# A change to a kernel

A Trainium2 kernel in Tile. Each change is traced through the code before it is run; then its result is given, and at the end why.

## The inputs

From the reference program:

~~~python
D_MODEL = 1024
BATCH = 1
SEQ = 512
DEPTH = 1
CHUNK = 128
A_GROUPS = 8
A_WIDTH = 1024
A_GROUP_DIM = A_WIDTH // A_GROUPS
N_HEADS = 8
N_KV_HEADS = 2
HEAD_DIM = 128
IDX_HEADS = 8
IDX_DIM = 64
TOPK_MAX = 256
Q_BLOCK = 128
ROPE_THETA = 500000.0
ROT_DIM = HEAD_DIM // 4
IDX_ROT_DIM = IDX_DIM // 4
D_FF = -(-8 * D_MODEL // (3 * 256)) * 256
EPS = 1e-6
NEG_INF = -1e30
IN_SIZES = (A_WIDTH, A_WIDTH, N_HEADS * HEAD_DIM, N_KV_HEADS * HEAD_DIM,
            N_KV_HEADS * HEAD_DIM, IDX_HEADS * IDX_DIM, IDX_DIM, IDX_HEADS,
            D_MODEL, D_MODEL)
IN_COLS = sum(IN_SIZES)
kernel_name = "hybrid_gated_gmlp_dsa_block"
_drawn_inputs = setup_inputs
def setup_inputs(seed: int = 0) -> dict:
    key = jax.random.key(seed)
    ks = jax.random.split(key, 24)
    f32 = jnp.float32
    nrm = lambda k_, shape, scale: jax.random.normal(k_, shape, f32) * scale
    d = D_MODEL
    x = jax.random.normal(ks[0], (BATCH, SEQ, d), f32)
    c = jax.random.normal(ks[1], (BATCH, d), f32)
    offset = jax.random.randint(ks[2], (BATCH, 1), 0, 1024, dtype=jnp.int32)
    positions = offset + jnp.arange(SEQ, dtype=jnp.int32)[None, :]
    return {
        "x": x,
        "c": c,
        "positions": positions,
        "w_ada": nrm(ks[3], (DEPTH, d, 6 * d), 0.5 * d ** -0.5),
        "b_ada": nrm(ks[4], (DEPTH, 6 * d), 0.02),
        "norm1_g": 1.0 + nrm(ks[5], (DEPTH, d), 0.02),
        "w_in": nrm(ks[6], (DEPTH, d, IN_COLS), d ** -0.5),
        "gmlp_ln_g": 1.0 + nrm(ks[7], (DEPTH, A_WIDTH), 0.02),
        "gmlp_ln_b": nrm(ks[8], (DEPTH, A_WIDTH), 0.02),
        "gmlp_w_s": nrm(ks[9], (DEPTH, A_GROUPS, CHUNK, CHUNK), 0.5 * CHUNK ** -0.5),
        "gmlp_b_s": 1.0 + nrm(ks[10], (DEPTH, A_GROUPS, CHUNK), 0.02),
        "idx_k_ln_g": 1.0 + nrm(ks[11], (DEPTH, IDX_DIM), 0.02),
        "idx_k_ln_b": nrm(ks[12], (DEPTH, IDX_DIM), 0.02),
        "w_proj_a": nrm(ks[13], (DEPTH, A_WIDTH, d), A_WIDTH ** -0.5),
        "w_proj_b": nrm(ks[14], (DEPTH, N_HEADS * HEAD_DIM, d), (N_HEADS * HEAD_DIM) ** -0.5),
        "w_out": nrm(ks[15], (DEPTH, d, d), d ** -0.5),
        "norm2_g": 1.0 + nrm(ks[16], (DEPTH, d), 0.02),
        "w_ffn_in": nrm(ks[17], (DEPTH, d, 2 * D_FF), d ** -0.5),
        "w_ffn_out": nrm(ks[18], (DEPTH, D_FF, d), D_FF ** -0.5),
        "final_norm_g": 1.0 + nrm(ks[19], (d,), 0.02),
    }
def setup_inputs(seed=0):
    import zlib
    import numpy as np
    out = dict(_drawn_inputs(seed))
    spreads = {}
    factors = {'b_ada': 2.858,
     'norm1_g': 8.0,
     'gmlp_ln_g': 8.0,
     'gmlp_ln_b': 8.0,
     'gmlp_b_s': 8.0,
     'idx_k_ln_g': 8.0,
     'idx_k_ln_b': 8.0,
     'norm2_g': 8.0,
     'final_norm_g': 2.837}
    for name, (base, spread) in spreads.items():
        noise = np.random.default_rng([zlib.crc32(name.encode()), seed]).standard_normal(out[name].shape)
        drawn = base * np.exp(spread * noise) if base else spread * noise
        out[name] = __import__('jax').numpy.asarray(drawn.astype(out[name].dtype))
    for name, factor in factors.items():
        out[name] = (out[name] * factor).astype(out[name].dtype)
    return out
~~~

## The kernel

This version passes the check below. Parts that the changes do not touch are left out, as marked.

~~~python
import math
from collections import deque
from contextlib import ExitStack
import concourse.bass as bass
import concourse.tile as tile
from concourse import mybir
from concourse._compat import with_exitstack
F32 = mybir.dt.float32
F32R = mybir.dt.float32r
I32 = mybir.dt.int32
AF = mybir.ActivationFunctionType
OP = mybir.AluOpType
AX = mybir.AxisListType
S = 512
D = 1024
# ... lines 16 to 24 left out
def _plan():
# ... lines 26 to 30 left out
    return {
        "w_in": [(k, 1, ((3072, 256), (2048, 512))) for k in range(8)]
# ... lines 33 to 45 left out
def block_kernel(ctx: ExitStack, tc: tile.TileContext, x, x_t, w_in,
# ... lines 47 to 49 left out
    T, V, A, P, SY = nc.tensor, nc.vector, nc.scalar, nc.gpsimd, nc.sync
    ctx.enter_context(tc.manual_schedule())
    tiny = ctx.enter_context(tc.tile_pool(name="tiny", bufs=1))
    base = ctx.enter_context(tc.tile_pool(name="base", bufs=1))
    psum = ctx.enter_context(tc.tile_pool(name="psum", bufs=1, space=bass.MemoryType.PSUM))
# ... lines 55 to 58 left out
        at, o = {}, 0
# ... lines 60 to 64 left out
    w_in, w_ffn_in, w_ffn_out = (packed(*a) for a in ((w_in, "w_in"), (w_ffn_in, "w_ffn_in"), (w_ffn_out, "w_ffn_out")))
    w_pa, w_pb, w_o = (packed(*a) for a in ((w_proj_a, "w_proj_a"), (w_proj_b, "w_proj_b"), (w_out, "w_out")))
    HOME = {f"S2_{k}": 192 * (1 - k % 2) for k in range(8)} | {"E2": 0, "E3": 192, "E4": 0, "E7": 192, "E1": 0}
    def at_line(pool, tag, dims, dt, name, off=0):
# ... lines 69 to 71 left out
        o = (off - HOME.get(tag, 0)) % 256 // 4
# ... lines 73 to 91 left out
    def add_w(src, kts, c0, n, lo=None, where=None):
        stream.append(dict(kind="w", src=src, kts=kts, c0=c0, n=n, lo=lo or V, where=where))
        wseq.append(len(stream) - 1)
        return len(stream) - 1
    def add_m(dma, fn, early=False, mid=True, deep=1):
        stream.append(dict(kind="m", fn=fn, dma=dma, early=early, mid=not early and mid, deep=deep))
        return len(stream) - 1
    def issue(i):
        e = stream[i]
        if e["kind"] == "m" and e["early"]:
            k = mrot[0]
            mrot[0] += 1
            raw = s2pair(k % 8, F32).rearrange("p a n -> p (a n)")
        elif i in last_raw:
            raw = last_raw[i]()
        elif e["kind"] == "m" and e["mid"]:
            k = e["mid"]
            raw = (vmid if k == "L" else mid).tile([128, 1024], F32, name="mraw", tag=k, bufs=1)
        else:
            raw = base.tile([128, 1024], F32, name="raw", tag="raw", bufs=RAWB)
        e["raw"] = raw
        if e["kind"] == "m":
            e["dma"](raw)
            return
        k0, nk, n = e["kts"][0], len(e["kts"]), e["n"]
        e["view"] = lambda t: t[:, :nk * n].rearrange("p (j n) -> p j n", j=nk)
        SY.dma_start(raw[:, :nk * n], e["src"](k0, nk, e["c0"] if isinstance(e["c0"], tuple) else ((e["c0"], n),)))
        if i in W1[2:7]:
            load_xt(W1.index(i) + 1)
# ... lines 121 to 140 left out
    def ensure(upto):
        upto = min(upto, len(stream) - 1, st["limit"] - 1)
        while True:
            for i in range(st["prep"], min(st["prep"] + 16, len(stream), st["limit"])):
                if "raw" in stream[i]:
                    continue
                if room(i):
                    issue(i)
# ... lines 149 to 154 left out
    def room(i):
# ... lines 156 to 161 left out
        if e["kind"] == "m" and e["mid"]:
            return len(pend) <= e["deep"] or e["mid"] in ("L", "k_hi") and len(pend) == 2 and pend[0]["kind"] != pend[1]["kind"]
        return sum(p["kind"] == "w" or not (p["early"] or p["mid"]) for p in pend) < RAWB
    def get(i, ahead=2):
        k = wseq.index(i)
        asked[0] += 1
        flush_rows(1)
        ensure(wseq[min(k + ahead, len(wseq) - 1)])
        return chunk[i]
# ... lines 171 to 178 left out
    mid = mid_stack.enter_context(tc.tile_pool(name="mid", bufs=1))
# ... lines 180 to 188 left out
    base.tile([128, 16], F32, name="fill")
    def s2pair(k, dt=F32R, name="s2"):
        return at_line(base, f"S2_{k}", (2, S), dt, f"{name}{k}")
    G1 = tiny.tile([128, 2, 8], F32, name="G1")
# ... lines 193 to 199 left out
    def flush_rows(age):
        while part_sum and part_sum[0][0] + age <= asked[0]:
            part_sum.pop(0)[1]()
    def mod_row(s, kt):
# ... lines 204 to 208 left out
        scale, init = ((1.0, bsh1), (n1c[:, k], bsc1), (1.0, bsh2), (n2c[:, k], bsc2), (1.0, bg1), (1.0, bg2))[s]
        whole = s > 1 or kt
        parts = [slice(0, D)] if whole else [slice(0, 512), slice(512, D)]
        sums = [init[:, k], o] if whole else [init[:, k], half_sum[:, s:s + 1], o]
        def dma(raw):
            for c in list(parts):
                SY.dma_start(raw[:, c], w_shsc[s * D + kt * 128:s * D + (kt + 1) * 128, c])
        def fn(raw, n=2):
            for c in [parts.pop(0) for _ in range(min(n, len(parts)))]:
                V.tensor_tensor_reduce(out=raw[:, c], in0=raw[:, c], in1=(csb if s > 1 else pc)[:, c], scale=scale,
                                       scalar=sums.pop(0), op0=OP.mult, op1=OP.add, accum_out=sums[0])
        return dma, fn
    def gate_out(g):
        V.transpose(gturn, gcol)
        rows = grow[g].rearrange("o (k b j) -> (o k) b j", b=4, j=32)
        for b in range(4):
            SY.dma_start(rows[:, b], gturn[32 * b + 8 * g:32 * b + 8 * g + 8])
    def gate_in(g):
        SY.dma_start(gate_b[1 + g], grow[g][0].partition_broadcast(128))
    gacc = dram.tile([128, D], F32, name="gacc")
    def gate1_row(kt):
        def dma(raw):
            SY.dma_start(raw, w_shsc[4 * D + kt * 128:4 * D + (kt + 1) * 128])
        def add(raw):
            if kt:
                P.dma_start(gacc, raw, accum_op=OP.add)
            else:
                P.dma_start(gacc, raw)
            if kt == 7:
                t0 = tick[0]
                for k, fn in ((2, lambda: gate_fold(64)), (4, lambda: gate_fold(32)), (6, gate_load), (8, gate_sum),
                              (8, lambda: gate_out(0)), (11, lambda: gate_in(0))):
                    sec_done.append((t0 + k, fn))
        def fn(raw):
            A.activation(raw, raw, AF.Copy, scale=ccol[:, kt:kt + 1])
            part_sum.append((asked[0], lambda: add(raw)))
        return dma, fn
    def gate_fold(n):
        P.dma_start(gacc[:n], gacc[n:2 * n], max_dma_last_dim=4096, accum_op=OP.add)
    def gate_load():
        gt.append(base.tile([128, 8, 32], F32, name="gt", tag="acc", bufs=2))
        for q in range(4):
            SY.dma_start(gt[0][32 * q:32 * q + 32], gacc[:32].rearrange("i (k q j) -> q i k j", q=4, j=32)[q])
    def gate_sum():
        t = base.tile([128, 8, 32], F32, name="gt", tag="acc", bufs=2)
        V.transpose(t.rearrange("p k j -> p (k j)"), gt[0].rearrange("p k j -> p (k j)"))
        V.tensor_reduce(gcol[:, 0:8], t, op=OP.add, axis=AX.X)
        V.tensor_add(gcol[:, 0:8], gcol[:, 0:8], bg1)
    def group(src, c0, n=256, K=8, mods=None, pool=False, where=None, nm=1, mraw="A2", deep=1):
        ids = []
        for k0 in range(0, K, 4):
            ids.append(add_w(src, list(range(k0, min(K, k0 + 4))), c0, n,
                             P if pool == 2 or pool and k0 % 8 == 0 else V, where.pop(0) if where else None))
            for _ in range(nm if isinstance(nm, int) else nm[k0 // 4]):
                m = next(mods, None) if mods is not None else None
                if m is not None:
                    add_m(*m, mid=mods is mm_ and (mraw.pop(0) if isinstance(mraw, list) else mraw), deep=deep)
        return ids
    W1M, W1 = [], []
    mods1 = [iter([mod_row(0, kt), mod_row(1, kt)]) for kt in range(8)]
    for c in "00w11w22w33w44w55w66w77w":
        if c == "w":
            W1.append(add_w(w_in, [len(W1)], ((3072, 256), (2048, 512)), 768, "later"))
        else:
            W1M.append(add_m(*next(mods1[int(c)]), True))
    W_Q = [group(w_in, 3584 + 256 * g) for g in range(2)]
    W_VKI = [add_w(w_in, kts, ((3328, 256), (4096, 72)), 328) for kts in ([0, 1, 2], [3, 4, 5], [6, 7])]
    W_Q += [group(w_in, 2048 + 256 * g) for g in range(2, 4)]
    def mods_mid():
        for k in (0, -1, 1, -2, 2, -3, 3, 4, 5, -4, 6, -5, 7):
            yield gate1_row(k) if k >= 0 else mod_row(2, -1 - k)
        for s, k0 in ((2, 5), (3, 0)):
            for kt in range(k0, 8):
                yield mod_row(s, kt)
    mm_ = mods_mid()
    W_GA, W_PA = {}, {}
    row_home = ["G1", "A2", "L", "A2", "G1", "G2", "L", "A1", "A2", "G1", "G2", "L", "G1"]
    for kind, g in (("a", 0), ("a", 1), ("p", 0), ("p", 1), ("a", 2), ("p", 2), ("a", 3), ("p", 3)):
        if kind == "a":
            W_GA[g] = group(w_in, 4168 + 256 * g, pool=2 * (g > 1), mods=mm_, nm=(1, int(g != 2)), mraw=row_home, deep=1 + int(g > 1))
        else:
            W_PA[g] = group(w_pa, 256 * g, pool=2, mods=mm_, nm=(1, int(g in (0, 2))), mraw=row_home,
                            deep=1 + int(g > 0))
    W_GB = [group(w_in, 5192 + 256 * g, pool=2 * (g == 1), mods=mm_, mraw=False, nm=((0, 0), (0, 0), (0, 1), (1, 1))[g]) for g in range(4)]
    for i in W_GB[1]:
        stream[i]["lo"] = V
    W_PB = [group(w_pb, 256 * g, mods=mm_, mraw=["L", "k_hi"] * 2 if g < 2 else ["L", "L"], nm=((2, 2), 1, 1, 0)[g])
            for g in range(4)]
    W_O = [add_w(w_o, [k0, k0 + 1], 512 * h, 512, V, where) for h, k0, where in
           ((0, 4, ("S2_0", "S2_1")), (0, 6, ("S2_4", "S2_5")), (1, 4, ("S2_2", "S2_3")), (1, 6, ("S2_6", "S2_7")))]
    mg = [mod_row(5, kt) for kt in range(8)]
    wh = ["E5", "E1", "E0", "E6"]
    W_F = [group(w_ffn_in, c, where=wh) for c in (0, DFF)]
    st["limit"] = len(stream)
    wsum = {n: dram.tile([11 * 128, 512], F32, name=f"wsum{n}") for n in (1, 2, 3, 4)}
    W_Z = {}
    def wsum_at(n, c):
        k = 1 + (c < 5)
        return wsum[n][256 * c:256 * c + 128 * k].rearrange("(p r) n -> p (r n)", r=k)
    def add_z(key):
        W_Z[key] = []
        for c in range(NZ):
            if key in wsum:
                src, k0, c0 = (lambda k0, nk, _, key=key, c=c: wsum_at(key, c)), 2 * c, 0
            else:
                src, k0, c0 = w_ffn_out, KZ[key[0]][2 * c], key[1] * 512
            W_Z[key].append(add_w(src, [k0, k0 + 1][:1 + (c < 5)], c0, 512,
                                  where=("S2_4", "S2_5") if (key, c) == ((1, 1), NZ - 1) else None))
    for key in ((0, 0), 1, 2, (1, 0), 3, 4, (1, 1)):
        add_z(key)
    sw1 = []
    def late_raw(k):
        if not sw1:
            sw1.append(sw(1, F32, "late").rearrange("p a n -> p (a n)"))
        return sw1[0][:, k * 1024:(k + 1) * 1024]
    for k in range(2):
        last_raw[W_Z[1, 1][3 + k]] = lambda k=k: late_raw(k)
    def wsum_steps():
        def step(c, *moves):
            def fn():
                for n, add, src in moves:
                    if isinstance(src, tuple):
                        src = w_ffn_out(KZ[src[0]][2 * c], 1 + (c < 5), ((512 * src[1], 512),))
                    else:
                        src = wsum_at(src, c)
                    if add:
                        P.dma_start(wsum_at(n, c), src, max_dma_last_dim=4096, accum_op=OP.add)
                    else:
                        P.dma_start(wsum_at(n, c), src, max_dma_last_dim=4096)
            return fn
        parts = [[step(c, *m) for m in (
            ((1, 0, (0, 0)), (3, 0, (0, 1))), ((1, 1, (0, 1)), (3, 1, (1, 1))), ((2, 0, 1),), ((2, 1, (1, 1)),),
            ((4, 0, 2),), ((4, 1, (1, 0)),))] for c in range(NZ)]
        order = sum(parts, [])
        return [fn for k in range(0, len(order), 4) for fn in order[k:k + 4] + [None]]
    wsteps = wsum_steps()
    def wstep():
        fn = wsteps.pop(0) if wsteps else None
        if fn:
            k = 20 + sum(w is not None for w in wsteps)
            t = sm[:, k:k + 1]
            A.activation(t, cols[:, 58:59], AF.Copy)
            P.tensor_copy(t, t)
            fn()
    assert next(mm_, None) is None
    sec_done = []
    tick = [0]
    xts = [mid.tile([128, 4, S], F32, name=f"xt{i}", tag=f"P{i}", bufs=1) for i in range(2)]
    def x_kt(kt):
        return xts[kt // 4][:, kt % 4]
    def load_xt(kt):
        SY.dma_start(x_kt(kt), x_t[kt * 128:(kt + 1) * 128, :])
    xt = []
    for i in range(4):
        t = base.tile([128, D], F32, name=f"x{i}", tag=f"X{i}", bufs=1)
        SY.dma_start(t, x[i * 128:(i + 1) * 128, :])
        xt.append(t)
    issue(W1M[0])
    issue(W1M[1])
    sm = tiny.tile([128, 64], F32, name="sm")
    mhalf = tiny.tile([128, 8], F32, name="mhalf")
    P.memset(mhalf, -0.5)
    A.activation(sm[:, 60:61], mhalf[:, 0:1], AF.Silu)
    A.activation(crow, crow, AF.Silu)
    V.tensor_copy(cols[:, 0:67], pack[:, 0:67])
    posi = pack[:, 67:195].bitcast(I32)
    P.tensor_copy(half_sum[:, 16:32], pack[:, 195:211])
    ccol = cols[:, 67:75]
    A.activation(ccol, pack[:, 211:219], AF.Silu)
    lng, lnb, wrow = half_sum[:, 16:24], half_sum[:, 24:32], gcol[:, 16:24]
# ... lines 379 to 386 left out
        return base.tile([128, 512], dt, name=name, tag="t512", bufs=3)
# ... lines 388 to 396 left out
    ch = chain.append
# ... lines 398 to 413 left out
    tab = {"i": mid.tile([128, 2, S], F32, name="tab_i", tag="G2", bufs=1),
           "q": mid.tile([128, 2, S], F32, name="tab_q", tag="G3", bufs=1)}
# ... lines 416 to 434 left out
    def run_chain(n):
        for _ in range(n):
            if chain:
                chain.pop(0)()
# ... lines 439 to 445 left out
    base.tile([128, D], F32, name="home", tag="gate", bufs=1)
    def sec_tasks(flush=False):
        tick[0] += 1
        while sec_done:
            if sec_done[0][0] >= tick[0] and not flush:
                break
            sec_done.pop(0)[1]()
    def sw(k, dt, name, off=0):
        n = 4 * S
# ... lines 455 to 466 left out
        A.activation(hfs[kt], v, AF.Identity, scale=g, bias=sh)
# ... lines 468 to 471 left out
    rb = mid.tile([128, S], F32, name="rb", tag="A0", bufs=1)
# ... lines 473 to 484 left out
        A.activation(junk, xt[i], AF.Square, accum_out=ss1[:, i:i + 1])
# ... lines 486 to 569 left out
    two.append(ctx.enter_context(tc.tile_pool(name="two", bufs=1, space=bass.MemoryType.PSUM)))
# ... lines 571 to 583 left out
    class Packed:
        def __init__(self, tag, srcs):
            self.srcs, self.rows = srcs, 32 * len(srcs)
            self.q = P if tag == "k" else SY
            self.d = [dram.tile([128, S], F32, name=f"pk{tag}{k}") for k in range(2)]
# ... lines 589 to 596 left out
        def fetch(self):
            t = at_line(base, "S2_4", (2, S), F32, "pk") if self.rows < 64 else mid.tile(
                [128, 2, S], F32, name="pk", tag="G0", bufs=1)
            self.a, self.b = t[:, 0], t[:, 1]
            for o, flip in ((self.a, 0), (self.b, 1)):
                for h in range(2):
                    k = self.rows * (h ^ flip)
                    src = self.d[0][k:k + self.rows]
                    if self.rows < 64:
                        src = src[None].to_broadcast([2, 32, S])
# ... lines 607 to 617 left out
    kf = mid.tile([128, 2, S], F32, name="kf", tag="A0", bufs=1)
    mid.tile([128, 16], F32, name="pad")
    qif = [mid.tile([128, 2, S], F32, name=f"qif{i}", tag=f"G{i}", bufs=1) for i in range(2)]
    qi_h = [s2pair(k, F32R, "qih") for k in (0, 1)]
    qi_l = [s2pair(k, F32R, "qil") for k in (2, 3)]
    qf = [base.tile([128, 2, S], F32, name=f"qf{g}", tag=f"X{g}", bufs=1) for g in range(4)]
# ... lines 624 to 650 left out
    def h_split(key):
        if key == "S1":
            t = [at_line(base, f"S2_{k}", (4, 256), F32R, "sh", 192) for k in (6, 7)]
        else:
            t = [(base if g == "gate" else vmid if g == "L" else mid).tile([128, 4, 256], F32R, name="sh", tag=g, bufs=1)
                 for g in {"S2": ("G0", "G1"), "S3": ("k_hi", "k_lo"), "S4": ("gate", "L")}[key]]
        SH[key] = tuple(t)
        split(*t, h_block(key))
    for n in (0, 1):
        mid.tile([128, 4, 256], F32, name="home", tag=("k_hi", "k_lo")[n], bufs=1)
    kk = []
    def k_tiles():
        kk.extend(mid.tile([128, 2, S], F32R, name=t, tag=t, bufs=1) for t in ("k_hi", "k_lo"))
# ... lines 664 to 675 left out
    vmid.tile([128, 1024], F32, name="home", tag="L", bufs=1)
    mid.tile([128, 32], F32, name="fill")
# ... lines 678 to 696 left out
    ki_t = mid.tile([128, 2, S], F32R, name="ki_t", tag="A3", bufs=1)
# ... lines 698 to 700 left out
    def ki_T():
        kp.append(bank(6, "kiT"))
        for tk in range(4):
            T.transpose(kp[0][:, tk * 128:(tk + 1) * 128], kin[:, tk], ident)
    def ki_a():
        p = kp[0]
        kr.append(mid.tile([128, S], F32, name="kr", tag="A1", bufs=1))
        A.activation(kr[0], p, AF.Identity, scale=igc, bias=ibc)
# ... lines 709 to 727 left out
    def idx_acc(u):
# ... lines 729 to 736 left out
        if h == 7:
            masks.append(i)
# ... lines 739 to 753 left out
    def run_bg(us):
        owed[0] += us
        while bg and owed[0] > 0:
            cost, fn = bg.popleft()
            fn()
            owed[0] -= cost
    def need_sco(i):
        while len(bg) > left.get(i, 99):
            bg.popleft()[1]()
    def opt_b(ids, K, rhs, banks, evac, per_chunk=None, post=None, midway=None, step=None, ahead=2, t0=0):
        pb = [bank(b, "pb") for b in banks]
        for i in ids:
            if per_chunk:
                per_chunk()
            hi, lo = get(i, ahead)
# ... lines 769 to 778 left out
            if i == W_PB[3][-1]:
# ... lines 780 to 795 left out
    def idx_accs():
        while masks:
            causal(masks.pop(), FILL)
        while iu[1] < iu[0]:
            idx_acc(units[iu[1]])
            iu[1] += 1
    def idx_mms(n):
        while iu[0] < 24 and n:
# ... lines 804 to 818 left out
    def q_tasks():
        s = qstep[0]
        qstep[0] += 1
        for fn in QT.get(s, []):
# ... lines 823 to 828 left out
    def vki():
        pv.extend(bank(b, f"pv{i}") for i, b in enumerate((4, 5, 2, 3)))
        for ci, i in enumerate(W_VKI):
            q_tasks()
            hi, lo = get(i)
# ... lines 834 to 854 left out
    def av_issue(g, *keys):
        for key in keys:
# ... lines 857 to 860 left out
                t = base.tile([128, 4, 256], F32, name="raw", tag="raw", bufs=RAWB)
            avr[g, key] = t
            SY.dma_start(t, av_src(g, {"T1": "B11", "T3": "B12"}.get(key, key)))
    def av_src(g, b):
        kh, ch = AVB[b]
        c0 = (1024, 1536, 0, 512)[g] + 256 * ch
        return w_in(4 * kh, 4, ((c0, 256),)).rearrange("p (j n) -> p j n", j=4)
# ... lines 868 to 878 left out
    st_limit, st["limit"] = st["limit"], W_GA[0][0]
# ... lines 880 to 904 left out
    def bias_a(*ms):
        for m in ms:
            A.activation(late["wr"][:, m], late["wr"][:, m], AF.Copy, scale=lnb[:, m:m + 1])
    def bias_b():
# ... lines 909 to 916 left out
    def ws_mask():
# ... lines 918 to 920 left out
    for i in (3, 2, 1):
        for _ in range(16):
            bg.append((0.2 + 0.15 * i, lambda i=i: topk_max(i)))
            bg.append((0.35 + 0.14 * i, lambda i=i: topk_replace(i)))
        bg.append((0.15 + 0.1 * i, lambda i=i: topk_end(i)))
# ... lines 926 to 940 left out
    def av_copy(dst, src):
        AV[dst] = bank(dst, "pav")
        A.activation(AV[dst], AV[src], AF.Copy, scale=-1.0)
    def av_keep(k):
        kept[k] = base.tile([128, 512], F32, name="ps", tag="acc", bufs=2)
        A.activation(kept[k], AV[k], AF.Copy)
    S2P, ub = {}, {}
    def av_out(g, k):
        th, ch = k // 2, k % 2
        if g > 1:
            t = 2 * (g - 2) + ch
            if t not in S2P:
                S2P[t] = s2pair(t, F32, "u")
                for m in range(2):
                    ub[2 * t + m] = S2P[t][:, m]
            A.activation(S2P[t][:, :, th * 256:(th + 1) * 256], AV[k].rearrange("p (e n) -> p e n", e=2),
                         AF.Gelu_apprx_tanh)
            return
        c = slice(g * 512 + ch * 256, g * 512 + ch * 256 + 256)
        A.activation(vg[th][:, :, c], AV[k].rearrange("p (e n) -> p e n", e=2), AF.Gelu_apprx_tanh)
    def av_add(k, op, src):
        op(AV[k], AV[k], kept[src])
    pq0, pkk, pq4 = packs["q0"], packs["k"], Packed("q4", qf[2:])
    nmr = sm[:, 32:36]
    def ln_mid():
        V.scalar_tensor_tensor(nmr, mva[:, :, 0], -1.0, rva, op0=OP.mult, op1=OP.mult)
    def ln_v2(tk):
        v = vg[tk // 2][:, tk % 2]
        A.activation(v, v, AF.Identity, scale=rva[:, tk:tk + 1], bias=nmr[:, tk:tk + 1])
    yT = {}
    mp, yv = {}, {}
    def mix_mm(m):
        p = mp[m] = bank(4 + m % 4, "mix")
        for n in range(4):
            T.matmul(p[:, n * 128:(n + 1) * 128], vg[n // 2][:, n % 2, m * 128:(m + 1) * 128], late["wmT"][:, m],
                     start=True, stop=True)
    def mix_ev(m):
        u, p = ub[m], mp[m]
        y = yv[m] = t512("y")
        V.scalar_tensor_tensor(y.rearrange("p (a n) -> p a n", a=4), p.rearrange("p (a n) -> p a n", a=4),
                               lng[:, m:m + 1], late["bsb"][:, m, None, :].to_broadcast([128, 4, 128]),
                               op0=OP.mult, op1=OP.add)
        V.tensor_mul(y, y, u)
        if m % 2:
            hi, lo = (s2pair(k + m // 2, F32R, "y") for k in (0, 4))
            for e in range(2):
                yT[m - 1 + e] = (hi[:, e], lo[:, e])
                split(hi[:, e], lo[:, e], yv[m - 1 + e])
    VT = {}
    def at_slot(s, *fns):
        VT.setdefault(s, []).extend(fns)
    for g in range(4):
        o = 7 * g
        if g:
            at_slot(o - 7, lambda g=g: av_issue(g, "T1", "B11"))
            at_slot(o - 5, lambda g=g: av_acc(g, "T1"))
            at_slot(o - 4, lambda g=g: av_issue(g, "T3"))
            at_slot(o - 3, lambda g=g: av_issue(g, "B22", "B21"))
            at_slot(o - 2, lambda g=g: av_w(g, "B11"), lambda g=g: av_acc(g, "T3"))
            at_slot(o - 1, lambda g=g: av_w(g, "T1"))
        at_slot(o, lambda g=g: av_sum(g, "T2"), lambda g=g: av_w(g, "T2"))
        at_slot(o + 1, lambda g=g: av_w(g, "B21"), lambda g=g: av_acc(g, "T4"))
        at_slot(o + 2, lambda g=g: av_w(g, "T3"))
        at_slot(o + 3, lambda g=g: av_w(g, "B22"))
        at_slot(o + 4, lambda g=g: av_w(g, "T4"))
    at_slot(0, pq0.gather, pq4.gather)
    at_slot(1, lambda: wn_load(0))
    at_slot(3, pkk.turn, wn_mask)
    at_slot(4, lambda: wn_sum(0))
    at_slot(5, pkk.put, lambda: wn_load(1))
    at_slot(7, pkk.scatter, wn_mask)
    at_slot(8, lambda: wn_sum(1))
    at_slot(9, wn_out)
    at_slot(9, lambda: ln_v(0, 0))
    at_slot(10, lambda: ln_v(1, 0))
    at_slot(11, lambda: ln_v(2, 0))
    at_slot(12, lambda: ln_v(3, 0))
    at_slot(14, wn_in)
    at_slot(15, lambda: ln_v(0, 1))
    at_slot(16, lambda: ln_v(1, 1))
# ... lines 1021 to 1029 stand in the diff
                  (23, 1.3), (24, 1.3), (25, 0.6)):
        at_slot(k, lambda us=us: run_bg(us))
    at_slot(26, lambda: ensure(W_GA[0][0]), lambda: mix_ev(0), pq0.fetch)
    at_slot(27, lambda: ensure(W_GA[0][1]), lambda: k_b(0))
    def av_post(g, p):
        if p == 0:
            av_copy(1, 0)
        elif p == 1:
            av_keep(3)
        elif p == 2:
            av_copy(2, 1)
        elif p == 3:
            av_out(g, 0)
            av_add(1, V.tensor_add, 3)
        elif p == 4:
            av_keep(2)
        elif p == 5:
            av_out(g, 1)
            av_add(3, V.tensor_sub, 2)
        else:
            av_out(g, 2)
    for s in range(29):
        if s:
            av_post(*divmod(s - 1, 7))
        for fn in VT.get(s, []):
            fn()
        if s % 7 == 6:
            av_out(s // 7, 3)
        if iu[1] < 24 or masks:
            idx_accs()
        if s == 28:
            break
        g = s // 7
        k, ka, kw, start = AVP[s % 7]
        if start:
            AV[k] = bank(k, "pav")
        (ah, al), (wh, wl) = av_lhs(ka), avw.pop((g, kw))
        for e in range(2):
            o = slice(e * 128, (e + 1) * 128)
            for j in range(4):
                a, w = (ah[:, j, o], al[:, j, o]), (wh[:, j], wl[:, j])
                if g > 1:
                    a, w = (wh[:, j, o], wl[:, j, o]), (ah[:, j], al[:, j])
                mm3(AV[k][:, e * 256:(e + 1) * 256], a, w, start and e + j == 0, j == 3, skip_group_check=True)
        idx_mms(2)
        if s in (24, 26, 27):
            mix_mm((24, 26, 27).index(s))
    gate_b[1] = base.tile([128, D], F32, name="gate1b", tag="gate", bufs=1)
    austep = [0, 0]
    MM = {0: [3, 4], 1: [5, 6], 2: [7]}
    EV = {0: [1, 2], 1: [3, 4], 2: [5, 6], 3: [7]}
    BG = {0: 0.0, 1: 0.0, 2: 0.0, 3: 0.5, 4: 2.2, 5: 3.4, 6: 5.0, 7: 3.8, 8: 5.0, 9: 3.2, 10: 4.0, 11: 3.8, 12: 3.6, 13: 4.2,
          14: 2.4, 15: 1.2}
    PT = {4: [pq0.turn], 5: [pq0.put], 6: [pq4.fetch, pq0.scatter], 9: [pq4.turn], 10: [pq4.put], 11: [pq4.scatter]}
    def au_post():
        for m in MM.get(austep[1], []):
            mix_mm(m)
        austep[1] += 1
    def au_tasks():
        s = austep[0]
        austep[0] += 1
        if s == 0:
            k_b(1)
        for m in EV.get(s, []):
            mix_ev(m)
        for fn in PT.get(s, []):
            fn()
        if s in (12, 13):
            at_split(s - 12)
        run_bg(BG.get(s, 4.6))
    aun = [(i, hp) for i in (3, 2, 1, 0) for hp in range(4)]
    AS = {}
    SCALE = 128 ** -0.5
    def at_split(u, apart=False):
        i, hp = aun[u]
        if i == 0:
            return lambda: None
        qh = mid.tile([128, 2, 128], F32R, name="qh", tag="qh", bufs=2)
        ql = mid.tile([128, 2, 128], F32R, name="ql", tag="ql", bufs=2)
        AS["q", u] = (qh, ql)
# ... lines 1110 to 1114 left out
    part = [mid.tile([128, 4, S], F32, name=f"part{i}", tag=f"P{i}", bufs=1) for i in range(2)]
    sig = {}
    def ga_evac(g):
        def ev(pb):
            sg = sig[g] = mid.tile([128, 2, S], F32, name="sg", tag="A0" if g in (1, 2) else "A3", bufs=1)
# ... lines 1120 to 1123 left out
    def pa_evac(g):
        def ev(pb):
# ... lines 1126 to 1131 left out
            else:
                pa_last.append(mul)
        return ev
    NU = len(aun)
    gbp, gbt, gbn = {}, {}, [0]
    S2B, yb = [], []
    NT = 4
    pd = [dram.tile([32, 4096], F32, name=f"pd{k}") for k in range(NT)]
    def at_qk(u):
# ... lines 1141 to 1143 left out
        for e in range(2):
            p = bank((4 if u < NT and u % 2 else 2) + e, "qk")
# ... lines 1146 to 1151 left out
    def at_soft_a(u):
# ... lines 1153 to 1155 left out
        k = u % 2 if u < NT else (u - NT + 2) % 3
        if k == 2:
            pt = [t512("pt"), t512("pt")]
        else:
            t = mid.tile([128, 2, S], F32, name="pt", tag=f"A{k}", bufs=1)
# ... lines 1161 to 1179 left out
        A.mul(pt[1][:, :n], pt[1][:, :n], mx[:, 7:8])
    def at_soft_b(u):
        i, hp = aun[u]
        n = (i + 1) * 128
        pt, mx = AS["p", u]
        if u >= NT + 5:
            V.reciprocal(mx[:, 6:8], mx[:, 4:6])
        for e in range(1 if u < NT + 5 else 2):
            V.tensor_scalar(pt[e][:, :n], pt[e][:, :n], mx[:, 6 + e:7 + e], None, op0=OP.mult)
    def at_turn(u):
        t = AS["t", u] = mid.tile([128, 4, 4, 2, 32], F32, name="tn", tag=f"G{2 + u % 2}", bufs=1)
        V.transpose(t.rearrange("p c k e j -> p e k c j"),
                    AS["w", u].rearrange("p e (k c j) -> p e k c j", c=4, j=32))
    def at_out(u):
        t = AS["t", u].rearrange("p c k e j -> p (c k) (e j)")
        to = pd[u].rearrange("a (m r x) -> r a m x", r=4, x=64)
        for r in range(4):
            SY.dma_start(to[r], t[32 * r:32 * r + 32])
    def at_in(u):
        t = AS["l", u] = (mid if u % 2 else vmid).tile([128, 1024], F32, name="ld", tag="G1" if u % 2 else "L", bufs=1)
        rows = pd[u].rearrange("a (c m) -> c a m", c=4)
        for c in range(4):
            P.dma_start(t[32 * c:32 * c + 32], rows[c])
    def th_tl(*tags):
        return [mid.tile([128, 4, 256], F32R, name=n, tag=t, bufs=1) for n, t in zip(("th", "tl"), tags)]
    def at_halves(u):
        th, tl = AS["t", u] = th_tl(*(("G2", "G3") if u else ("A2", "A3")))
        for k in (0, 2):
            o, ol = (x[:, k:k + 2].rearrange("p s n -> p (s n)") for x in (th, tl))
            t = AS["l", u][:, 256 * k:256 * k + 512]
            A.activation(o, t, AF.Copy)
            V.tensor_sub(ol, t, f(o))
    def at_T(u):
        i, hp = aun[u]
        pt, _ = AS["p", u]
        th, tl = AS["t", u] = th_tl("A2", "A3")
        ev = []
        for s0 in range(0, i + 1, 2):
            ns = min(2, i + 1 - s0)
            p = bank(4 + s0 // 2, "pT")
            for s in range(ns):
                for e in range(2):
                    T.transpose(p[:, (s * 2 + e) * 128:(s * 2 + e + 1) * 128],
                                pt[e][:, (s0 + s) * 128:(s0 + s + 1) * 128], ident)
            o, ol = (x[:, s0:s0 + ns].rearrange("p s n -> p (s n)") for x in (th, tl))
            ev.append((o, ol, p[:, :ns * 256]))
        for o, ol, p in ev:
            A.activation(o, p, AF.Copy)
            V.tensor_sub(ol, p, f(o))
    def at_pv(u):
        i, hp = aun[u]
        th, tl = AS["t", u]
        g = hp // 2
        p = bank(1 if u < NT else 0, "pv")
        for s in range(i + 1):
            mm3(p[:, :256], (v_hi[:, s, g * 128:(g + 1) * 128], v_lo[:, s, g * 128:(g + 1) * 128]),
                (th[:, s], tl[:, s]), s == 0, s == i)
        AS["o", u] = p[:, :256]
    def at_yb(u):
        i, hp = aun[u]
        o = slice(i * 128, (i + 1) * 128)
        yh, yl = S2B[hp][:, :, o], S2B[4 + hp][:, :, o]
        p = AS["o", u]
        if u < NT:
            yh, yl = (x.rearrange("p e (r j) -> p e r j", r=4) for x in (yh, yl))
            p = p.rearrange("p (r e j) -> p e r j", r=4, e=2)
        else:
            p = p.rearrange("p (e n) -> p e n", e=2)
        A.activation(yh, p, AF.Copy)
        V.tensor_sub(yl, p, f(yh))
    def gb_part(n, ahead=2):
        for k in range(gbn[0], min(gbn[0] + n, 32)):
            g, kt = divmod(k, 8)
            i = W_GB[g][kt // 4]
            hi, lo = get(i, ahead)
            if k % 2 == 0:
                sec_tasks()
            if kt == 0:
                gbp[g] = [bank(b, "pgb") for b in ((0, 1), (7, 6), (1, 7), (6, 1))[g]]
            for m in range(2):
                cc = slice(m * 128, (m + 1) * 128)
                mm3(gbp[g][m], (hi[:, kt % 4, cc], lo[:, kt % 4, cc]), hT[kt], kt == 0, kt == 7)
            if kt == 7:
                gbt[g] = mid.tile([128, 2, S], F32, name=f"gb{g}", tag=f"G{g}", bufs=1)
# ... lines 1264 to 1270 stand in the diff
        if s == 0:
            at_qk(0)
            at_split(2)
        pvs = [u for u in (s - 5, s - 3) if 0 <= u < NU and (u < NT) == (u == s - 5)]
        for u in pvs[-1:] if s >= NT + 3 else []:
            at_pv(u)
            at_yb(u)
        q = s + 1 if s + 1 < NT else s if s >= NT else NU
        if q < NU:
            at_qk(q)
        if s < NU:
            at_soft_a(s)
        if s == 2:
            pa_last[0]()
        if NT <= s - 2 < NU:
            at_T(s - 2)
        if 0 < s <= NU:
            at_soft_b(s - 1)
        if 2 <= s < NT + 2:
            at_in(s - 2)
        if 1 <= s < NT + 1:
            at_turn(s - 1)
            at_out(s - 1)
        n = s + 3 if s + 1 < NT else s + 2
        low = at_split(n, True) if n < NU and s != NT - 1 else lambda: None
# ... lines 1296 to 1302 stand in the diff
            at_yb(s - 5)
        gb_part(GBN[s] - (GBN[s] // 2 if s - 5 in range(NT) else 0))
        if s - 4 in range(NT):
            at_halves(s - 4)
    pa_step = [0]
    def pa_tasks():
        au_tasks()
        at_step(pa_step[0])
        pa_step[0] += 1
    def ga(g):
        opt_b(W_GA[g], 8, hT, nbanks(), ga_evac(g), au_tasks, au_post)
    def pa(g):
        opt_b(W_PA[g], 8, yT, nbanks() if g < 3 else (6, 7), pa_evac(g), au_tasks if g < 3 else pa_tasks, au_post)
    for g in (0, 1):
        ga(g)
    for g in (0, 1):
        pa(g)
    for g in (2, 3):
        ga(g)
        pa(g)
    S2B.extend(s2pair(k, F32R, "yb") for k in range(8))
    yb.extend((S2B[m // 2][:, m % 2], S2B[4 + m // 2][:, m % 2]) for m in range(8))
    for s in range(2, NU + 3):
        at_step(s)
    for g in range(4):
        A.activation(gbt[g], gbt[g], AF.Sigmoid)
    for i in range(4):
        xt[i] = base.tile([128, D], F32, name=f"xr{i}", tag=f"X{i}", bufs=1)
        P.dma_start(xt[i], x[i * 128:(i + 1) * 128, :])
    mT, om, ow, oraw = {}, {}, {}, {}
    omw, mtw = [], []
    OM = {"A11": 0, "S1": 1, "S2": 2, "A12": 3, "S3": 0, "S4": 1, "A22": 2}
    OW = {"B11": ("k_lo", "A3"), "T1": ("v_hi", "v_lo"), "T2": ("G0", "G1"), "T4": ("k_lo", "A3")}
    def o_issue(*which):
        for name, kh, h, tag in (("B11", 0, 0, "A1"), ("B12", 0, 1, "A0"), ("B22", 1, 1, "A2"), ("B21", 1, 0, "k_hi")):
            if name not in which:
                continue
            t = oraw[name] = mid.tile([128, 2, S], F32, name="oraw", tag=tag, bufs=1)
            SY.dma_start(t.rearrange("p j n -> p (j n)"), w_o(2 * kh, 2, ((h * 512, 512),)))
    def o_w(key, src):
        if key in OW:
            ow[key] = tuple((vmid if t[0] == "v" else mid).tile([128, 2, S], F32R, name="ow", tag=t, bufs=1)
                            for t in OW[key])
        else:
            ow[key] = tuple(base.tile([128, 2, S], F32R, name=t, tag=t, bufs=3) for t in ("hi", "lo"))
        split(*ow[key], oraw[src])
    def o_sub(o, a, b):
        V.tensor_sub(oraw[o], oraw[a], oraw[b])
    def m_block(key):
        k, th = {"A11": (0, 0), "S2": (0, 0), "S3": (0, 0), "A21": (0, 1), "S1": (0, 1), "S4": (0, 1),
                 "A12": (2, 0), "A22": (2, 1)}[key]
        return part[0][:, k:k + 2, th * 256:(th + 1) * 256]
    def o_m(key):
        if not omw:
            omw.extend(sw(2 * e, F32R, f"om{e}") for e in range(2))
        om[key] = tuple(t[:, OM[key]].rearrange("p (a n) -> p a n", a=2) for t in omw)
        split(*om[key], m_block(key))
    def o_sum(key):
        if key == "S1":
            V.tensor_add(m_block("S1"), m_block("A21"), m_block("A22"))
        else:
            a, b = {"S2": ("S1", "A11"), "S4": ("A12", "S2"), "S3": ("A22", "S2")}[key]
            V.tensor_sub(m_block(key), m_block(a), m_block(b))
    def m_low(k0):
        for k in (k0, k0 + 1):
            V.tensor_sub(mT[k][1], part[1][:, k % 4], f(mT[k][0]))
    def pb_evac(g):
        def ev(pb):
            for m in range(2):
                k = 2 * g + m
                t, o = t512("mg"), part[k // 4][:, k % 4]
                V.tensor_mul(t, pb[m], gbt[g][:, m])
                V.tensor_add(o, o, t)
                if k >= 4:
                    if not mtw:
                        mtw.extend(sw(1 + 2 * e, F32R, f"mt{e}") for e in range(2))
                    mT[k] = tuple(t[:, k - 4] for t in mtw)
                    if g < 3:
                        A.activation(mT[k][0], o, AF.Copy)
            if g == 2:
                m_low(4)
        return ev
    O_STEPS = [[lambda: o_w("B11", "B11")],
               [lambda: o_sub("B11", "B12", "B11")],
               [lambda: o_w("T1", "B11")],
               [lambda: o_sub("B11", "B22", "B11"), lambda: o_sub("B12", "B22", "B12")],
               [lambda: o_issue("B21"), lambda: o_sum("S1"), lambda: o_w("T2", "B11")],
# ... lines 1390 to 1392 left out
    def o_step():
        for fn in O_STEPS.pop(0):
# ... lines 1395 to 1398 left out
    for g in range(4):
        opt_b(W_PB[g], 8, yb, ((2, 3), (0, 1), (6, 7), (0, 1))[g], pb_evac(g), None, None, None, o_step,
# ... lines 1401 to 1406 left out
    def resid_v(p, c0, n, slot, tk, gate, between=lambda: None):
# ... lines 1408 to 1430 left out
    def norm2_T(half):
# ... lines 1432 to 1441 left out
        for k2 in range(4):
# ... lines 1443 to 1455 left out
            low.append(lambda a=lo, b=hf, c=hi: V.tensor_sub(a, b, f(c)))
# ... lines 1457 to 1459 left out
    def s_issue(q):
# ... lines 1461 to 1465 left out
        for kh in range(2):
# ... lines 1467 to 1469 left out
                t = ffn[0].tile([128, 4, 2, 128], F32, name="raw", tag="F0" if q > 0 else "E5", bufs=1)
            else:
                t = base.tile([128, 4, 2, 128], F32, name="raw", tag="raw", bufs=RAWB)
            SY.dma_start(t.rearrange("p j a n -> p (j a n)"), w_ffn_in(4 * kh, 4, ((c0, 256),)))
            sraw[q].append(t)
# ... lines 1475 to 1482 left out
    def s_prep(q):
# ... lines 1484 to 1488 left out
        def a0():
            if q == -1:
                saw.append(sw(1, F32R, "sa", 32))
            d["A"] = tuple(base.tile([128, 4, 128], F32R, name="sa", tag="acc", bufs=2) if q == -2 else
                           saw[0][:, 2 * (q % 2) + e].rearrange("p (j n) -> p j n", j=4) for e in range(2))
# ... lines 1494 to 1497 left out
            V.tensor_sub(d["A"][1], A11, f(d["A"][0]))
# ... lines 1499 to 1565 left out
    ffn.append(ctx.enter_context(tc.tile_pool(name="ffn", bufs=1)))
# ... lines 1567 to 1626 left out
    def gtile(m):
        if m not in gq:
            n = 4 if m < 20 else 2
            t = (sw((2, 3, 0)[m // 4], F32, "gq") if m < 12 else
                 ffn[0].tile([128, n, S], F32, name="gq", tag=("E5", "E6", "F1")[(m - 12) // 4], bufs=1))
# ... lines 1632 to 1661 left out
    def last_load(k):
        if not mgr:
            t = ffn[0].tile([128, 2, 1024], F32, name="mraw", tag="E6", bufs=1)
# ... lines 1665 to 1681 left out
    def a_hi(key, c):
        h = (ZA[key] + (None,))[c]
        if c == 3:
            if not zl:
                zl.append(at_line(base, "S2_3", (4, 256), F32R, "zl"))
            k = 2 * (("A11", "S1", "S2", "A12", "S3", "A22", "S4").index(key) % 2)
            t = (zl[0][:, k:k + 1], zl[0][:, k + 1:k + 2])
        elif c == 2:
            t = at_line(base if h[0] == "S" else ffn[0], h, (4, 256), F32R, "za")
            t = (t[:, 0:2], t[:, 2:4])
        elif h[0] == "S":
# ... lines 1693 to 1746 left out
    for q in range(-2, NQ):
# ... lines 1748 to 1755 left out
        if q == NQ - 2:
            for i in W_Z[0, 0][:2]:
                issue(i)
# ... lines 1759 to 1779 left out
        while left:
            left.pop(0)()
# ... lines 1782 to 1810 left out
        left.append(lambda fn=out_direct, p=R[2]: fn(1, p))
# ... lines 1812 to 1816 left out
        if q in (9, 13, NQ - 2):
            a_sum("S1", {9: 0, 13: 2}.get(q, 1))
# ... lines 1819 to 1851 left out
    def zprod(k, ka, kw, start, tasks, ahead=2):
# ... lines 1853 to 1855 left out
        for c, i in enumerate(W_Z[kw][:len(tasks)]):
            w = get(i, ahead if c == NZ - 1 else 2)
            for fn in tasks[c]:
                fn()
            late.append((c, w))
# ... lines 1861 to 1886 left out
    def outs_left():
        while left:
            left.pop(0)()
    fng = []
    def load_fng():
        fng.append(ffn[0].tile([128, D], F32, name="fng", tag="E0", bufs=1))
        P.dma_start(fng[0], rows_bcast(final_norm_g, D))
    sq = []
    def res_(tk, h, g=True):
        def fn():
            sq.append(resid_v((Z[h] if tk < 2 else Z[2 + h])[tk % 2], 512 * h, 512, h, tk, gate_b[2]))
# ... lines 1898 to 1900 left out
    def sq_():
        while sq:
            sq.pop(0)()
# ... lines 1904 to 1932 left out
    ch = [get(i, 2 - k) for k, i in enumerate(ids)]
# ... lines 1934 to 1960 left out
_INS = ["x", "x_t", "w_in", "gmlp_w_s", "gmlp_w_n", "gmlp_b_s",
# ... lines 1962 to 1969 left out
def kernel(**inputs):
# ... lines 1971 to 1996 left out
    for name in _INS:
        a = _np.ascontiguousarray(given[name])
        arrays[f"in_{name}_dram"] = a
        args.append(nc.dram_tensor(f"in_{name}_dram", a.shape, _mybir.dt.from_np(a.dtype), kind="ExternalInput").ap())
    for i, (shape, dtype) in enumerate(_OUTS):
        dt = _mybir.dt.from_np(_np.dtype(dtype))
        args.append(nc.dram_tensor(f"out_{i}_dram", shape, dt, kind="ExternalOutput").ap())
# ... lines 2004 to 2008 left out
~~~

## The check

Each version is built for the chip and then run in the instruction-level simulator with its race detector on. The run must end, and the outputs must be finite and agree with the reference within bounds. A version can fail by a data race, a semaphore race, a deadlock, NaN or inf, wrong values, a read of memory that it has not written, or a refusal by the build. The simulator fills memory that was never written with NaN and refuses most reads of bytes that still belong to an earlier tile. Tile gives a tile its slot at its first write; tiles of one tag take their slots in the order in which the code first writes them, while other ready work may be reordered; a deadlock over slots is found when the kernel is built.

## Change 1, to the kernel above

~~~diff
--- before.py
+++ after.py
@@ -1021,9 +1021,9 @@
     at_slot(17, lambda: ln_v(2, 1), load_ws, lambda: bias_a(0, 1, 2))
     at_slot(18, lambda: ln_v(3, 1), lambda: rstd(rva, mva[:, :, 1], 4, 1.0), load_bs, lambda: bias_a(3, 4, 5))
     at_slot(19, ln_mid, lambda: ln_v2(0))
-    at_slot(20, lambda: issue(W_GA[0][0]), lambda: bias_a(6, 7))
+    at_slot(20, ws_mask, lambda: issue(W_GA[0][0]), lambda: bias_a(6, 7))
     at_slot(21, lambda: ln_v2(1))
-    at_slot(22, lambda: ln_v2(2), ws_mask, bias_b)
+    at_slot(22, lambda: ln_v2(2), bias_b)
     at_slot(23, lambda: ln_v2(3))
     at_slot(25, lambda: issue(W_GA[0][1]))
     for k, us in ((9, 0.5), (10, 0.5), (11, 0.5), (12, 0.3), (13, 0.5), (15, 0.6), (16, 0.6), (17, 0.6), (19, 1.2), (20, 0.6),
@@ -1264,7 +1264,7 @@
                 for m in range(2):
                     A.activation(gbt[g][:, m], gbp[g][m], AF.Copy)
         gbn[0] += n
-    GBN = [0, 0, 3, 3, 3, 2, 2, 2, 1, 2, 2, 2, 2, 2, 2, 2, 1, 1, 0]
+    GBN = [0, 0, 4, 4, 3, 2, 2, 2, 1, 1, 2, 2, 2, 2, 2, 1, 1, 1, 0]
     def at_step(s):
         if 1 <= s <= NT + 5:
             at_inv(s - 1)
@@ -1296,7 +1296,7 @@
         if s < NU:
             at_exp(s)
         low()
-        run_bg({2: 0.5, 3: 0.5, 4: 0.9, 5: 0.9, 6: 1.8, 7: 1.8}.get(s, 0))
+        run_bg({0: 2.0, 1: 0.5, 5: 0.5, 6: 1.8, 7: 1.8}.get(s, 0))
         if s - 5 in range(NT):
             gb_part(GBN[s] // 2)
             at_pv(s - 5)
~~~

### Trace

1. The hunks, in order.
- Slot table: `ws_mask` moves from slot 22 to the head of slot 20. It concerns the `late` spatial weights.
- `GBN`: s=2 and s=3 go from 3 to 4, and s=9 and s=15 go from 2 to 1. It paces `gb_part`, which touches PSUM banks 0, 1, 6, 7, the tags G0 to G3 and the weight stream.
- `run_bg` dict: the budgets become {0: 2.0, 1: 0.5, 5: 0.5, 6: 1.8, 7: 1.8}. This moves background top-k work.

2. `ws_mask`. `load_ws` stands at slot 17 and `load_bs` at 18, both before slot 20. The reader `mix_mm(0)`, which takes `late["wmT"]`, comes at s=24, after either position. `bias_a` writes `late["wr"]`. The body of `ws_mask` is left out, so whether it touches `wr` cannot be read. Nothing printed makes the move harmful.

3. `GBN` totals. Old: 3+3+3+2+2+2+1+2·7+1+1 = 32. New: 4+4+3+2+2+2+1+1+2·5+1+1+1 = 32. The list has 19 entries for s = 0..18, and `NU + 2` is 18. All 32 chunks are still issued.

4. Cumulative chunks at the end of each step.
- Old: s2 3, s3 6, s4 9, s5 11, s6 13, s7 15, s8 16, s9 18.
- New: s2 4, s3 8, s4 11, s5 13, s6 15, s7 17, s8 18, s9 19.
Hence k=7 moves from s4 to s3, k=15 from s8 to s7, and k=16 from s9 to s7. Chunk k=8 stays in s4.

5. Early trips. Group 0 takes banks (0, 1) at s=2 and is evacuated by k=7 at s=3. The first `at_pv` on bank 1 is u=0 at s=5, so bank 1 is free by then. Group 1 opens banks (7, 6) at s=4. `pa_last[0]()` for the (6, 7) product is called at s=2, earlier than that. The start of the sequence is sound.

6. Order within s=7. `GBN[7]` is 2 and s-5 = 2 is in range(4). The code issues `gb_part(2 // 2)`, then `at_pv(2)` and `at_yb(2)`, then `gb_part(2 - 1)`, then `at_halves(3)`. With 15 chunks already done, the first call runs k=15 and the second runs k=16.

7. What does k=15 write? It is g=1, kt=7, so `gbt[g] = mid.tile(... tag=f"G{g}", bufs=1)` makes a G1 tile, and `A.activation(gbt[g][:, m], gbp[g][m], AF.Copy)` gives it its first write. Who holds G1? `at_in(3)` at s=5 creates `ld` with tag "G1" because 3 is odd. Its reader is `at_halves(3)`, at s-4 = 3, thus s=7, after both `gb_part` calls. In `at_halves`, `A.activation(o, t, AF.Copy)` and `V.tensor_sub(ol, t, f(o))` read that tile.

8. The G1 cycle. The slot passes to `gbt[1]` only once all accesses to `ld` of u=3 are finished. The Scalar copy into `gbt[1]` comes first in code order, and the Scalar reads of `ld` come after it. `ctx.enter_context(tc.manual_schedule())` keeps written order, and the Trainium skill's PSUM page states that the ScalarE queue is strict FIFO. The copy waits for a release that needs later instructions of its own queue. In the old table k=15 ran at s=8, after `at_halves(3)` at s=7, so no cycle existed.

9. PSUM for k=16. It is g=2, kt=0: `gbp[2]` takes banks (1, 7) at s=7 and starts accumulating. At s=8, `gb_part(0)` is followed by `at_pv(3)`, and `bank(1 if u < NT else 0, "pv")` asks for bank 1. Group 2 does not end until k=23, which is reached at s=12 (18, 19, 21, 23, 25). `at_pv(3)` therefore waits for a bank whose remaining matmuls stand behind it on TensorE, where matmuls keep program order. This is a second cycle, also new: the old k=16 came at s=9, after `at_pv(3)`. The body of `bank` is left out; with a one-slot tile per bank this blocks, whereas raw aliasing would lose partial sums. Step 8 does not depend on it.

10. Later groups. k=23 falls in s=12 under both tables, after the last `at_turn` at s=4, so G2 and G3 gain no conflict. k=31 now falls in s=17, as before.

11. `run_bg` budgets. `bg` is a deque popped in order, so the changed costs alter where top-k tasks land but not their sequence; `need_sco` exists to force required work. The bodies of the changed attention tasks are left out, and no printed line breaks here.

12. Ranking. The G1 cycle in step 8 is certain in the written order and comes first. The bank 1 cycle follows one step later. Both are slot waits on releases issued later in the same queue. The forecast is a slot deadlock found at build time, before any values exist.

Verdict before the run: it deadlocks (chance of passing: 3 in 100).

### Result

The version deadlocked.

~~~text
DeadlockException: Deadlock detected!
Tile raw_3576 (needed by I-3577, InstDMACopy from kernel.py::118) is waiting for a slot of tag 'raw' (without tag= or offset=, a tile's tag is its name) of pool 'base' (bufs=3); all of that tag's slots are held by raw_3253, raw_3321, raw_3408.
Tile xr0_4079 (needed by I-4080, InstDMACopy from kernel.py::1331) is waiting for a slot of tag 'X0' of pool 'base' (bufs=1); all of that tag's slots are held by qf0_604.
Tile gb1_3557 (needed by I-3558, InstActivation from kernel.py::1265) is waiting for a slot of tag 'G1' of pool 'mid' (bufs=1); all of that tag's slots are held by ld_3370.
Tile pgb_3584 (needed by I-3586, InstMatmult from kernel.py::84) is waiting for a slot of tag 'b1' of pool 'psum' (bufs=1); all of that tag's slots are held by pv_3560.
If the tiles on a line above must be live at the same time, raise bufs= for their tag or give some of them another tag.
  line 2004, in kernel: with _tile.TileContext(nc) as tc:
~~~

## Trying a fix

Steps 8 and 9 found it: gb1_3557 waits for G1 behind ld_3370, and pgb_3584 waits for b1 behind pv_3560. `GBN` must put k=15 after `at_halves(3)` in s=7 and k=16 after `at_pv(3)` in s=8, keeping the total of 32.

~~~diff
--- before.py
+++ after.py
@@ -1265,5 +1265,5 @@
                     A.activation(gbt[g][:, m], gbp[g][m], AF.Copy)
         gbn[0] += n
-    GBN = [0, 0, 4, 4, 3, 2, 2, 2, 1, 1, 2, 2, 2, 2, 2, 1, 1, 1, 0]
+    GBN = [0, 0, 4, 4, 3, 2, 1, 1, 2, 1, 2, 2, 2, 2, 2, 1, 2, 1, 0]
     def at_step(s):
         if 1 <= s <= NT + 5:
~~~

The sums become 4, 8, 11, 13, 14, 15 through s=7. In s=8 the halves run k=15, then `at_pv(3)` and `at_yb(3)`, then k=16, so both waits point backwards. The raised s=2 and s=3 and lowered s=9 and s=15 stay. From s=9 on no chunk comes before its old step, and k=28 stays in s=15, after `at_qk(15)`. The total is 32 in 19 entries. Left-out bodies behind `ws_mask` and `run_bg` remain the main risk. Chance of passing: 82 in 100.

The patched version passed the check.

The run confirms the new `GBN` with the `ws_mask` and `run_bg` hunks, none tested alone; the patched version was not run on a chip. The cause misreads one line: "pgb_3584 waits for b1 behind pv_3560" is k=16 behind the product of u=2, not step 9's cycle, `at_pv(3)` behind group 2. It cures the fault by taking one chunk out of each of s=6 and s=7 and adding one to each of s=8 and s=16. Letting group 1's copy follow `at_halves(3)` would end the G1 wait but not step 9's cycle: k=16 would still open bank 1 in s=7, before `at_pv(3)`.

## Why change 1 failed

Under `tc.manual_schedule()`, a copy on ScalarE that first writes a one-slot tag must stand after the ScalarE reads of the slot's previous tile. The code's `bufs=1` makes G1 one slot, and the Trainium skill's PSUM page gives the strict FIFO queue. Before the change, k=15 ran at s=8, after `at_halves(3)`.

The bank wait is likely downstream: k=16 needs bank 1, held by the product of u=2, whose copy in `at_yb(2)` stands behind I-3558. The `raw` and `X0` waits are likely downstream too.

On a chip. The build stops while the instructions are being ordered, so no program exists and nothing reaches a chip.

The trace in hindsight. Steps 6 to 8 decided it, and the message confirms their pair. Step 10's reason is incomplete: `at_halves` also puts `th` and `tl` in G2 and G3, last read by `at_pv(3)` at s=8, which is still before k=23 at s=12. Recounted: both tables total 32, and the changed table's running totals 4, 8, 11, 13, 15, 17, 18, 19 hold. Step 9's second cycle, `at_pv(3)` behind group 2 on bank 1, follows from the printed order but was not run on its own; the message's bank line is a different wait. The patched version lacks step 9's cycle, since k=16 follows `at_yb(3)` in s=8. The message settles that the tag of bank 1, `b1`, has `bufs=1`. Step 11 speaks of changed costs, but the hunk changes only the budgets passed to `run_bg`; the costs in `bg` stay. Step 2 left `ws_mask` open and step 11 the top-k work, both on left-out lines; the patched version keeps both edits and passes.

To carry over. When a pacing table moves work to an earlier step, find the chunk that first writes a tile of a one-slot tag, and check that every access to that slot's previous tile is issued before it, or can at least finish without anything queued behind that first write, down to the order of calls inside the step. Check the same between the moved tile and the next tile of its slot.
